# A change to a kernel

A Trainium2 kernel in Tile. Each change is traced through the code before it is run; then its result is given, and at the end why.

## The inputs

From the reference program:

~~~python
D_MODEL = 1024
BATCH = 1
SEQ = 256
DEPTH = 2
GRID_W = 64
CTX_LEN = 256
EPS = 1e-6
GLA_HEADS = 4
GLA_DK = 64
GLA_DV = 128
GLA_GATE_RANK = 16
GLA_GATE_NORM = 16.0
GLA_CHUNK = 64
MLA_HEADS = 4
MLA_NOPE = 128
MLA_ROPE = 64
MLA_V = 128
MLA_Q_RANK = 256
MLA_KV_RANK = 128
MLA_SCALE = (MLA_NOPE + MLA_ROPE) ** -0.5
ROPE_BASE = 10000.0
Q_BLOCK = 128
GLA_QK_W = GLA_HEADS * GLA_DK
GLA_V_W = GLA_HEADS * GLA_DV
MLA_V_W = MLA_HEADS * MLA_V
D_MIX = GLA_V_W + MLA_V_W
IN_PARTS = (('gla_q', GLA_QK_W), ('gla_k', GLA_QK_W), ('gla_v', GLA_V_W),
            ('gla_gf', GLA_GATE_RANK), ('gla_gb', GLA_GATE_RANK), ('gla_r', GLA_V_W),
            ('mla_cq', MLA_Q_RANK), ('mla_ckv', MLA_KV_RANK), ('mla_kr', MLA_ROPE))
D_IN = sum(w for _, w in IN_PARTS)
ALL_PARTS = tuple(n for n, _ in IN_PARTS)
CTX_STATE_PARTS = ('gla_k', 'gla_v', 'gla_gf', 'gla_gb', 'mla_ckv', 'mla_kr')
D_FF_DENSE = 2816
N_EXPERTS = 8
TOP_K = 2
D_FF_EXPERT = 3584
N_MOE = DEPTH // 2
def setup_inputs(seed: int = 0) -> dict:
    key = jax.random.key(seed)
    ks = iter(jax.random.split(key, 32))
    nrm = lambda shape, scale: jax.random.normal(next(ks), shape, jnp.float32) * scale
    gain = lambda shape: 1.0 + 0.02 * jax.random.normal(next(ks), shape, jnp.float32)
    D = D_MODEL
    return {
        'x': nrm((BATCH, SEQ, D), 1.0),
        'c': nrm((BATCH, D), 1.0),
        'ctx': nrm((BATCH, CTX_LEN, D), 1.0),
        'c_ctx': nrm((D,), 1.0),
        'w_mod': nrm((DEPTH, D, 6 * D), 0.5 * D ** -0.5),
        'b_mod': nrm((DEPTH, 6 * D), 0.02),
        'ln1_g': gain((DEPTH, D)),
        'ln2_g': gain((DEPTH, D)),
        'w_in': nrm((DEPTH, D, D_IN), D ** -0.5),
        'w_gla_g2': nrm((DEPTH, 2, GLA_GATE_RANK, GLA_QK_W), GLA_GATE_RANK ** -0.5),
        'b_gla_g2': nrm((DEPTH, 2, GLA_QK_W), 0.1),
        'gla_norm_g': gain((DEPTH, GLA_DV)),
        'mla_q_norm_g': gain((DEPTH, MLA_Q_RANK)),
        'w_uq': nrm((DEPTH, MLA_Q_RANK, MLA_HEADS * (MLA_NOPE + MLA_ROPE)), MLA_Q_RANK ** -0.5),
        'mla_kv_norm_g': gain((DEPTH, MLA_KV_RANK)),
        'w_ukv': nrm((DEPTH, MLA_KV_RANK, MLA_HEADS * (MLA_NOPE + MLA_V)), MLA_KV_RANK ** -0.5),
        'w_out': nrm((DEPTH, D_MIX, D), D_MIX ** -0.5),
        'ffn_w_gate': nrm((N_DENSE, D, D_FF_DENSE), D ** -0.5),
        'ffn_w_up': nrm((N_DENSE, D, D_FF_DENSE), D ** -0.5),
        'ffn_w_down': nrm((N_DENSE, D_FF_DENSE, D), D_FF_DENSE ** -0.5),
        'router_w': nrm((N_MOE, D, N_EXPERTS), D ** -0.5),
        'exp_w_gate': nrm((N_MOE, N_EXPERTS, D, D_FF_EXPERT), D ** -0.5),
        'exp_w_up': nrm((N_MOE, N_EXPERTS, D, D_FF_EXPERT), D ** -0.5),
        'exp_w_down': nrm((N_MOE, N_EXPERTS, D_FF_EXPERT, D), D_FF_EXPERT ** -0.5),
        'final_norm_g': gain((D,)),
    }
def setup_inputs(seed=0):
    import zlib
    import numpy as np
    out = dict(_drawn_inputs(seed))
    spreads = {}
    factors = {'ln1_g': 4.993,
     'ln2_g': 4.263,
     'b_gla_g2': 4.007,
     'gla_norm_g': 6.498,
     'mla_q_norm_g': 8.0,
     'mla_kv_norm_g': 8.0,
     'final_norm_g': 2.855}
    for name, (base, spread) in spreads.items():
        noise = np.random.default_rng([zlib.crc32(name.encode()), seed]).standard_normal(out[name].shape)
        drawn = base * np.exp(spread * noise) if base else spread * noise
        out[name] = jnp.asarray(drawn.astype(out[name].dtype))
    for name, factor in factors.items():
        out[name] = (out[name] * factor).astype(out[name].dtype)
    return out
~~~

## The kernel

This version passes the check below. Parts that the changes do not touch are left out, as marked.

~~~python
from contextlib import ExitStack
import numpy as np
import concourse.bass as bass
import concourse.tile as tile
from concourse import mybir
from concourse._compat import with_exitstack
F32 = mybir.dt.float32
F32R = mybir.dt.float32r
U8 = mybir.dt.uint8
U32 = mybir.dt.uint32
I32 = mybir.dt.int32
AF = mybir.ActivationFunctionType
ALU = mybir.AluOpType
AX = mybir.AxisListType
PSUM = bass.MemoryType.PSUM
P = 128
KD = 8
# ... lines 18 to 20 left out
SCALE = 192.0 ** -0.5
FT0 = 22
PARTS = [(0, 8), (8, 8), (16, 6)]
NE = 8
NCH = 7
# ... lines 26 to 32 stand in the diff
@with_exitstack
def backbone(ctx: ExitStack, tc: tile.TileContext, io, out, dbg=None, upto="all"):
    nc = tc.nc
    dbg = dbg or {}
    def dump(name, ap):
        if name in dbg:
            nc.sync.dma_start(dbg[name], ap)
    def pool(stack, name, bufs=1, **kw):
        return stack.enter_context(tc.tile_pool(name=name, bufs=bufs, reuse_waits="tile", **kw))
    cst = pool(ctx, "cst")
    hm = pool(ctx, "hm")
    xp = pool(ctx, "xp")
    ps = pool(ctx, "ps", space=PSUM)
    dram = pool(ctx, "dram", space=bass.MemoryType.DRAM)
    def bank(name, tag="pj"):
        return ps.tile([P, 512], F32, tag=tag, name=name, bufs=2)
    def log_exp_set():
        tc.keep_in_program_order(nc.scalar.preload_act_table_set(LOGEXP))
# ... lines 51 to 55 left out
    ident = cf[:, C_ID:C_ID + P]
# ... lines 57 to 69 left out
    sg = cst.tile([P, 16], F32, name="sg")
    def log_sigmoid(o, x):
        nc.scalar.activation(o, x, AF.Abs)
        nc.scalar.activation(o, o, AF.Exp, scale=-1.0)
        nc.scalar.activation(o, o, AF.Ln, bias=one)
# ... lines 75 to 79 left out
    def mm3(o, ah, al, bh, bl, first, last):
        nc.tensor.matmul(o, ah, bh, start=first, stop=False)
        nc.tensor.matmul(o, ah, bl, start=False, stop=False)
        pe_last[:] = [nc.tensor.matmul(o, al, bh, start=False, stop=last).ins]
    def split(src, hi, lo, eng=None):
        nc.scalar.activation(hi, src, AF.Copy)
        (eng or nc.vector).tensor_sub(lo, src, hi.bitcast(F32))
    def rstd_of(ms, n, tp, tag, preload=False):
# ... lines 88 to 110 left out
    def token_rs(st_, tp, tag, preload=False):
# ... lines 112 to 126 left out
    def x_rs(st_, r, tp, tag, preload=False):
# ... lines 128 to 143 left out
        hi = [hm.tile([P, 4, 512], F32R, tag="hi", name=f"{name}hi{i}", bufs=2) for i in range(2)]
        lo = [hm.tile([P, 4, 512], F32R, tag="lo", name=f"{name}lo{i}", bufs=2) for i in range(2)]
        def at(tiles):
            get = lambda k: tiles[k // 4][:, k % 4]
            get.whole = tiles
            return get
        return at(hi), at(lo)
    def modulated(xT, n, rs, a, b, hi, lo, tp, tag, ks=range(KD)):
# ... lines 152 to 166 left out
    right = ExitStack()
    mraw, pe_last = [], []
# ... lines 169 to 173 left out
        return stream.tile(shape, F32, tag="raw", name=name, bufs=2)
    def w_split(src, n, name, eng=None, shape=None):
        hi = stream.tile([P, KD, P], F32R, tag="whi", name=f"{name}h", bufs=2)[:, :n]
        lo = stream.tile([P, KD, P], F32R, tag="wlo", name=f"{name}l", bufs=2)[:, :n]
# ... lines 178 to 194 left out
    def mod_group(chunks, src=None, tag="pj"):
# ... lines 196 to 217 left out
    def mod_chunks(layer, groups, src=None):
# ... lines 219 to 221 left out
        for _ in steps:
# ... lines 223 to 229 left out
    start = boot.enter_context(tc.tile_pool(name="start", bufs=6, side=SIDE_R, reuse_waits="tile"))
    x_rs(x_sums(xT, "l0", lambda k: start.tile([P, 512], F32, tag="sq", name=f"sq0{k}", bufs=2)), rs0, start, "l0")
    drain(mod_group([(0, 0), (0, 2)], start, "t2"))
# ... lines 233 to 241 left out
        raw = tp.tile([P, G_KM], F32, tag="gcr", name="gcr", bufs=1)
        nc.sync.dma_start(raw, io["gcst"][:, G_TM:G_KM])
        nc.gpsimd.tensor_copy(tmr.rearrange("p a b -> p (a b)"), raw)
        raw = tp.tile([P, G_KM], F32, tag="gcr", name="gcr2", bufs=1)[:, :G_END - G_KM]
# ... lines 246 to 248 left out
    def layer_mix(layer, xT, x_src, fill, end, begun=None):
        ctx_on = layer == 0
        NQ = 512 if ctx_on else 256
        with ExitStack() as ll:
# ... lines 253 to 265 left out
                def cut(p_, i):
                    hi, lo = w_split(w_first[p_][:, :, 4 * i:4 * i + 4], KD, f"w0_{p_}{i}", shape=dict(j=2))
                    return [(hi[:, j], lo[:, j]) for j in range(2)]
# ... lines 269 to 359 left out
            if layer == 0:
                nc.sync.dma_start(cf[:, C_ONE:], io["cst"][:, C_ONE:])
                with tc.tile_pool(name="gcr", bufs=1, reuse_waits="tile") as gcr:
# ... lines 363 to 504 left out
    def hi_lo(tp, hi_tag, lo_tag, n, name, lo_tp=None):
# ... lines 506 to 517 left out
        nxt = queries(0)
# ... lines 519 to 536 left out
                    mx = tmp.tile([P, 4], F32, tag="mx", name=f"mx{layer}_{h}{q}", bufs=3)
# ... lines 538 to 556 left out
    def gla_states(layer, g1, tmp, kq, vt, kc, w2):
# ... lines 558 to 601 left out
        S = {(3, 0): pst[:, 2, :, 0], (2, 1): pst[:, 3, :, 1]}
# ... lines 603 to 612 left out
    def gla_tile(layer, t, g1, tmp, kq, vt, S, ghi, glo, cross):
# ... lines 614 to 616 left out
        for p_ in range(2):
# ... lines 618 to 640 left out
            for hh in range(2):
# ... lines 642 to 650 left out
                at = g1.tile([P, 64], F32, tag="at", name=f"at{tag}{hh}", bufs=4)
# ... lines 652 to 658 left out
                for d in range(2):
                    if (t, d) in S:
                        nc.tensor.matmul(oo, kz[r, 6 + d], S[t, d][r, p_], start=first, stop=False)
                        first = False
# ... lines 663 to 671 left out
        def done(go, mhi, mlo):
            tr = bank(f"tr{layer}_{t}", "t2")
# ... lines 674 to 680 left out
    def ffn(xT):
        with ExitStack() as ll:
            fm = ll.enter_context(tc.tile_pool(name="fm", bufs=4, reuse_waits="tile"))
            a2, sh2, g2 = scales(0, 1)
# ... lines 685 to 691 left out
            tmp = pool(ll, "ftmp")
            drain(mod_group([(0, 10), (0, 11), (1, 0), (1, 1)], fm))
            steps = mod_chunks(1, ((2, 3, 4, 5), (6, 7, 10, 11)), fm)
            for k0, nk in PARTS:
                ghi = fp.tile([P, KD, 512], F32R, tag="ghi", name=f"ghi{k0}")
                glo = fp.tile([P, KD, 512], F32R, tag="glo", name=f"glo{k0}")
                for t in range(nk):
                    raw = raw_tile([P, 2, KD, P], f"rg{k0 + t}")
                    nc.sync.dma_start(raw, io["w_gu"][k0 + t])
                    oo = []
                    for i in range(2):
                        hi, lo = w_split(raw[:, i], KD, f"g{k0 + t}{i}")
# ... lines 704 to 712 left out
                for t in range(KD):
# ... lines 714 to 716 left out
                    hi, lo = w_split(raw[:, t % 2, :nk], nk, f"d{k0}_{t}")
# ... lines 718 to 720 left out
                    for s in range(2):
                        w = slice(256 * s, 256 * s + 256)
                        nc.vector.scalar_tensor_tensor(xT[:, t, w], y[:, w], g2[:, t, s:s + 1], xT[:, t, w],
                                                       op0=ALU.mult, op1=ALU.add)
            sq = [hm.tile([P, 4, 512], F32, tag="lo", name=f"sq1{i}", bufs=2) for i in range(2)]
            log_exp_set()
            rs = x_rs(x_sums(xT, "l1", lambda k: sq[k // 4][:, k % 4]), glc.tile([P, 512], F32, name="rs1"), tmp, "l1")
            drain(mod_group([(1, 8), (1, 9)], fm, "t1"))
        dump("x1", xT)
        return rs
    def open_moe():
        a2, sh2, g2 = scales(1, 1)
        tok = pool(right, "tok", side=SIDE_R)
        mraw.append(right.enter_context(tc.tile_pool(name="mraw", bufs=8, side=SIDE_R, reuse_waits="tile")))
        x = tok.tile([P, 2, 1024], F32, name="xtok")
        mc = tok.tile([P, M_END], F32, name="mc")
        nc.sync.dma_start(mc, io["mcst"])
        wr = tok.tile([P, KD, 32], F32, name="wr")
        nc.sync.dma_start(wr, io["w_r"])
        wsh = tok.tile([P, KD, NE], F32, name="wsh")
        nc.vector.tensor_mul(wsh, wr[:, :, :NE], sh2[:, :, 0:1].to_broadcast([P, KD, NE]))
        csum = tok.tile([P, NE], F32, name="csum")
        nc.vector.tensor_reduce(csum, wsh.rearrange("p k e -> p e k"), axis=AX.X, op=ALU.add)
        nc.vector.tensor_mul(wr, wr, a2[:, :, 0:1].to_broadcast([P, KD, 32]))
        lc = bank("lc", "t2")
# ... lines 746 to 757 left out
        def each(xT, k):
# ... lines 759 to 761 left out
            kk = 0 if solo else k % 2
# ... lines 763 to 777 left out
    def moe(xT):
        mr = mraw[0]
        with ExitStack() as ll:
            mp = pool(ll, "moe")
            tmp = pool(ll, "mtmp")
            x, mc, lg, a2, sh2, g2 = (moe_in[n] for n in ("x", "mc", "lg", "a2", "sh2", "g2"))
# ... lines 784 to 789 left out
            rooted = moe_in["exp"]
# ... lines 791 to 801 left out
            thi, tlo = tx[:, 0], tx[:, 1]
            for t in range(2):
                nc.scalar.activation(thi[:, t], x[:, t], AF.Copy, scale=rs[:, t:t + 1])
            mx = mp.tile([P, 2, 8], F32, name="mx")
# ... lines 806 to 811 left out
            oh = mp.tile([P, 2, 2, 8], F32, name="oh")
# ... lines 813 to 817 left out
            ones = cf[:, C_ONE:C_ONE + P]
            nc.tensor.matmul(pp[:, 0:16], mc[:, M_TRI:M_TRI + P], msel.rearrange("p t e -> p (t e)"), start=True, stop=False)
            nc.tensor.matmul(pp[:, 8:16], ones, msel[:, 0, :], start=False, stop=True)
            pos = mp.tile([P, 2, 8], F32, name="pos")
            nc.vector.scalar_tensor_tensor(pos, pp[:, :16].rearrange("p (t e) -> p t e", t=2), 1.0, msel,
                                           op0=ALU.add, op1=ALU.mult)
            dump("pos", pos)
            with tc.issue_after(ready):
                for t in range(2):
# ... lines 827 to 1064 stand in the diff
                    junk = mp.tile([P, 512], F32, tag="sg", name=f"junk{n}{t}", bufs=2)
                    nc.scalar.activation(junk, x[:, t, 512 * n:512 * n + 512], AF.Square, scale=1.0 / 32,
                                         accum_out=fs[:, t, n:n + 1])
            res = hm.tile([P, 2, 1024], F32, tag="lo", name="res", bufs=2)
            for t in range(2):
                nc.vector.scalar_tensor_tensor(res[:, t], x[:, t], -0.5, lnrow, op0=ALU.mult, op1=ALU.mult)
            rs = token_rstd(2, fs, "o")
# ... lines 1072 to 1089 left out
    nc.sync.dma_start(spill, xT[:, :, :256])
    xT = layer_mix(1, xT, spill, iter(()), open_moe, begun)
    if xT is None:
        pre.close()
        return
# ... lines 1095 to 1100 stand in the diff
    c = np.zeros((P, C_END), f)
    i = np.arange(P)
    c[i, C_ID + i] = 1
    j = i % 64
    jj = j % 32
    part = np.where(jj < 16, i + 16, i - 16)
    c[part, C_PERM + i] = np.where(jj < 16, -1, 1)
# ... lines 1108 to 1110 left out
    t = np.arange(256)
    pos = np.where((j < 32)[:, None], (t // 64)[None], (t % 64)[None]).astype(f)
    ang = (pos * inv[j % 16][:, None]).astype(f)
    c[:, C_COS:C_COS + 256] = np.cos(ang)
    c[:, C_SIN:C_SIN + 256] = np.sin(ang)
    c[:, C_M256:C_M256 + 32] = 1.0 / 256
    c[:, C_M128:C_M128 + 32] = 1.0 / 128
# ... lines 1118 to 1124 stand in the diff
    tq, tk = np.zeros((P, 2, NLEV, 64), f), np.zeros((P, 2, NLEV, 64), f)
    for lv, b in enumerate(BS):
        n, j = np.arange(64) // b, np.arange(64) % b
        ref = (2 * b * n + b)[None]
        lft, rgt = ref - b + j[None], ref + j[None]
# ... lines 1130 to 1140 left out
def layout(x, c, ctx, c_ctx, w_mod, b_mod, ln1_g, ln2_g, w_in, w_gla_g2, b_gla_g2, gla_norm_g,
# ... lines 1142 to 1146 left out
    rows = [b_mod.reshape(96, P), ln1_g.reshape(16, P), ln2_g.reshape(16, P), final_norm_g.reshape(8, P),
# ... lines 1148 to 1168 left out
    ukv = w_ukv.reshape(2, P, 4, 2, P)
    r["w_ukv"] = a(np.stack([ukv[:, :, :, 0].transpose(0, 3, 2, 1), ukv[:, :, :, 1]], 2))
    r["w_out"] = a(w_out.reshape(2, KD, P, 4, 2, P).transpose(0, 3, 2, 4, 1, 5))
    gu = np.stack([ffn_w_gate[0], ffn_w_up[0]], 0)
    r["w_gu"] = a(gu.reshape(2, KD, P, FT0, P).transpose(3, 2, 0, 1, 4))
    r["w_d"] = a(ffn_w_down[0].reshape(FT0, P, 4, 2, P).transpose(2, 1, 3, 0, 4))
# ... lines 1175 to 1183 stand in the diff
    nc = _bacc.Bacc("TRN2", target_bir_lowering=False, num_devices=1)
    io = {n: nc.dram_tensor(f"in_{n}", v.shape, mybir.dt.from_np(v.dtype), kind="ExternalInput").ap()
          for n, v in arrays.items()}
    out = nc.dram_tensor("out_0", (P, 2, 1024), F32, kind="ExternalOutput").ap()
    dbg = {n: nc.dram_tensor(f"dbg_{n}", s, F32, kind="ExternalOutput").ap() for n, s in (dbg_shapes or {}).items()}
    with tile.TileContext(nc) as tc:
        backbone(tc, io, out, dbg, upto)
# ... lines 1191 to 1198 left out
~~~

## The check

Each version is built for the chip and then run in the instruction-level simulator with its race detector on. The run must end, and the outputs must be finite and agree with the reference within bounds. A version can fail by a data race, a semaphore race, a deadlock, NaN or inf, wrong values, a read of memory that it has not written, or a refusal by the build. The simulator fills memory that was never written with NaN and refuses most reads of bytes that still belong to an earlier tile. Tile gives a tile its slot at its first write; tiles of one tag take their slots in the order in which the code first writes them, while other ready work may be reordered; a deadlock over slots is found when the kernel is built. The race detector takes semaphore waits and drains, with what follows from them, as order. Queue order serves between TensorE's matmuls and transposes, except in the row-tile case below; on another engine it does not order a compute instruction's write after an earlier compute instruction's read, whatever the distance. It also counts as data races, when nothing orders them, two engines on one PSUM bank and 32-partition quadrant, reads included; two matmuls from different row tiles of one tiling mode into one bank and quadrant; and two Pool instructions in which different Q7 cores both read or both write the same 16 partitions, the cores being counted from each operand's start partition. A wait on an engine's compute instruction covers its earlier compute instructions. Most reads of SBUF or PSUM bytes last written under another tensor's name are refused, padding included.

## Change 1, to the kernel above

~~~diff
--- before.py
+++ after.py
@@ -26,7 +26,8 @@
 LOGEXP = "natural_log_exp_and_others"
 (C_O32, C_ID, C_BC, C_ONE, C_S32, C_M256, C_M128, C_PERM, C_DUP, C_DUPS, C_COS, C_SIN, C_END) = (
     0, 32, 160, 672, 800, 832, 864, 896, 1024, 1152, 1280, 1536, 1792)
-M_TRI, M_IOTA, M_FOLD, M_END = 0, 128, 392, 400
+M_TRI, M_IOTA, M_FOLD, M_END = 0, 128, 488, 496
+NS, MORE = 96, 2
 V_BM, V_LN1, V_LN2, V_FIN, V_GLA, V_QN, V_KVN, V_C, V_END = 0, 96, 112, 128, 136, 138, 142, 144, 160
 G_TM, G_KM, G_MK, G_END = 0, 1920, 2176, 2560
 Q_W, K_W, E_W = 64 * NLEV, 64 * (NLEV - 1), 960
@@ -827,238 +828,251 @@
                     nc.vector.scalar_tensor_tensor(tlo[:, t], x[:, t], rs[:, t:t + 1], thi[:, t].bitcast(F32),
                                                    op0=ALU.mult, op1=ALU.subtract)
             one_up = M_IOTA + 1
-            iota = mc[:, one_up:one_up + P]
-            def sel_tile(name):
-                return mp.tile([P, 2, 2, P], F32R, tag="sel", name=name, bufs=2)
-            def sel_t_tile(name):
-                return mp.tile([P, 256], F32R, tag="selT", name=name, bufs=2)
-            wsl = mp.tile([P, NE], F32, name="wsl")
+            iota = mc[:, one_up:one_up + NS]
+            xsp = pool(ll, "xsp")
+            zp = pool(ll, "zp")
+            mr2 = pool(ll, "mraw2", bufs=MORE)
+            rot = [0]
+            def load(src, name):
+                n = rot[0] % (12 + MORE)
+                rot[0] += 1
+                if n < 8:
+                    raw = mr.tile([P, 2048], F32, tag="mraw", name=name)
+                elif n < 12:
+                    raw = hm.tile([P, 2048], F32, tag=("hi", "lo")[n // 2 % 2], name=name, bufs=2)
+                else:
+                    raw = mr2.tile([P, 2048], F32, tag="mraw", name=name)
+                nc.sync.dma_start(raw, src)
+                return raw
+            def zeroed(shape, name, tp, dt=F32, **kw):
+                z = tp.tile(shape, dt, name=name, **kw)
+                (nc.vector if tp is ps else nc.gpsimd).memset(z.bitcast(F32), 0.0)
+                return z
+            T, Tt = (zeroed([P, 512], n, ps, tag="t0", bufs=2) for n in ("T", "Tt"))
+            Y, Y3 = (zeroed([P, 512], n, ps, tag="t1", bufs=2) for n in ("Y", "Y3"))
+            sc2 = zeroed([P, 2, 256], "sc2", zp, F32R)
+            sc3 = zeroed([P, 4, 256], "sc3", zp, F32R)
             def select(e):
-                sel = sel_tile(f"sel{e}")
+                sel = xsp.tile([P, 2, 2, NS], F32R, tag="sel", name=f"sel{e}", bufs=2)
                 for i in range(2):
                     for t in range(2):
                         nc.vector.tensor_scalar(sel[:, t, i, :], iota, pos[:, t, e + i:e + i + 1], None, op0=ALU.is_equal)
                 return sel
-            def select_t(e, sel):
-                o = bank(f"st{e}", "t2")
-                for t in range(2):
-                    nc.tensor.transpose(o[:, t * P:t * P + P], sel[:, t, :].bitcast(F32), ident)
-                for t in range(2):
-                    nc.tensor.matmul(o[:, 256:264], sel[:, t, :].bitcast(F32), comb[:, t, :], start=t == 0, stop=t == 1)
-                sel_t = sel_t_tile(f"selT{e}")
-                nc.scalar.activation(sel_t, o[:, :256], AF.Copy)
-                nc.vector.tensor_copy(wsl[:, e:e + 1], o[:, 256 + e:257 + e])
-                return sel_t
-            def gather(sl, n, tag):
-                xhi = hm.tile([P, KD, 256], F32R, tag="hi", name=f"xhi{tag}", bufs=2)
-                xlo = hm.tile([P, KD, 256], F32R, tag="lo", name=f"xlo{tag}", bufs=2)
+            def gather_pair(e):
+                sel = select(e)
+                xs = xsp.tile([P, KD, 2, NS], F32, tag="xs", name=f"xs{e}", bufs=2)
                 for k in range(KD):
-                    o = bank(f"gx{tag}_{k}", "t2")[:, :n]
+                    o = bank(f"gx{e}_{k}", "t2")[:, :2 * NS]
                     for i, src in enumerate((thi, tlo)):
                         for t in range(2):
-                            nc.tensor.matmul(o, src[:, t, k * P:k * P + P], sl(t), start=i + t == 0, stop=i + t == 2)
-                    f = mp.tile([P, 512], F32, tag="sg", name=f"gf{tag}_{k}", bufs=2)[:, :n]
-                    nc.scalar.activation(xhi[:, k, :n], o, AF.Identity, bias=sh2[:, k, 0:1], scale=a2[:, k, 0:1])
-                    nc.scalar.activation(f, o, AF.Identity, bias=sh2[:, k, 0:1], scale=a2[:, k, 0:1])
-                    nc.vector.tensor_sub(xlo[:, k, :n], f, xhi[:, k, :n].bitcast(F32))
-                return xhi, xlo
-            def gather_pair(e):
-                sel = select(e)
-                return sel, gather(lambda t: sel[:, t, :, :], 256, f"{e}")
-            def esplit(src, name, eng=None):
-                hi = mp.tile([P, 1024], F32R, tag="ehi", name=f"{name}h", bufs=4)
-                lo = mp.tile([P, 1024], F32R, tag="elo", name=f"{name}l", bufs=4)
-                if len(src.shape) == 3:
-                    split(src, *(v.rearrange("p (k c) -> p k c", c=src.shape[2]) for v in (hi, lo)), eng)
-                else:
-                    split(src, hi, lo, eng)
-                return hi, lo
-            def load(src, shape, name):
-                raw = mr.tile(shape, F32, tag="mraw", name=name)
-                nc.sync.dma_start(raw, src)
-                return raw
-            def expert(tag, wg, wu, wd, xhi, xlo, xs, w_slot, sel_t):
-                y, hid = [], {}
-                def gate_up(c, i):
-                    o = bank(f"eg{tag}_{c}{i}", f"t{i}")
-                    w_ = (wg, wu)[i]
-                    for half in range(2):
-                        if tag == "0" and c == 2 and 2 * i + half < len(early):
-                            raw = early[2 * i + half]
-                        else:
-                            raw = load(w_(c, half), [P, 4, 512], f"r{tag}_{c}{i}{half}")
-                        for q in range(2):
-                            n = raw.shape[1] // 2
-                            src = raw[:, n * q:n * q + n, :]
-                            hi, lo = esplit(src if n == 4 else src.rearrange("p k f -> p (k f)"), f"e{tag}_{c}{i}{half}{q}",
-                                            nc.gpsimd if tag == "0" and c + i == 0 else None)
-                            for kk in range(2):
-                                k = 4 * half + 2 * q + kk
-                                w = slice(kk * 512, kk * 512 + 512)
-                                mm3(o, xhi[:, k, xs], xlo[:, k, xs], hi[:, w], lo[:, w], k == 0, k == KD - 1)
-                    if i == 0:
-                        hid[c] = o
-                        return
-                    s = mp.tile([P, 512], F32, tag="sg", name=f"sg{tag}_{c}", bufs=2)
-                    tc.keep_in_program_order(nc.scalar.activation(s, hid[c], AF.Silu))
-                    hid[c] = o, s
-                def gated(c):
-                    o, s = hid[c]
-                    tc.keep_in_program_order(nc.vector.tensor_mul(s, o, s))
-                    hid[c] = s
-                def turn(c):
-                    tr = bank(f"tr{tag}_{c}", "t2")
-                    for f in range(4):
-                        nc.tensor.transpose(tr[:, f * P:f * P + P], hid[c][:, f * P:f * P + P], ident)
-                    hh = mp.tile([P, 512], F32R, tag="hh", name=f"hh{tag}_{c}", bufs=2)
-                    hl = mp.tile([P, 512], F32R, tag="hl", name=f"hl{tag}_{c}", bufs=2)
-                    tc.keep_in_program_order(nc.scalar.activation(hh, tr, AF.Copy))
-                    tc.keep_in_program_order(nc.vector.tensor_sub(hl, tr, hh.bitcast(F32)))
-                    hid[c] = hh, hl
-                def down(c):
-                    if c == 0:
-                        y.extend(bank(f"ye{tag}{n}") for n in range(2))
-                    hh, hl = hid.pop(c)
-                    for half in range(2):
-                        raw = load(wd(c, half), [P, 2, 1024], f"d{tag}_{c}{half}")
-                        for q in range(2):
-                            f = 2 * half + q
-                            hi, lo = esplit(raw[:, q, :], f"d{tag}_{c}{f}")
-                            fs = slice(f * P, f * P + P)
-                            for n in range(2):
-                                w = slice(512 * n, 512 * n + 512)
-                                mm3(y[n], hh[:, fs], hl[:, fs], hi[:, w], lo[:, w],
-                                    c == 0 and f == 0, c == NCH - 1 and f == 3)
-                def scatter():
-                    yhi, ylo = yhl[:, 0], yhl[:, 1]
-                    fs = [yfg[:, 0, n] for n in range(2)]
-                    for n, f in enumerate(fs):
-                        if tag == f"{NE - 1}":
-                            nc.vector.scalar_tensor_tensor(f, y[n], w_slot, g2row[:, n], op0=ALU.mult, op1=ALU.mult)
-                        else:
-                            nc.scalar.activation(f, y[n], AF.Copy, scale=w_slot)
-                            nc.gpsimd.tensor_mul(f, f, g2row[:, n])
-                    yield
-                    for n, f in enumerate(fs):
-                        split(f, yhi[:, n, :], ylo[:, n, :])
-                    for n in range(2):
-                        yield
-                        for t in range(2):
-                            o = bank(f"sc{tag}_{n}{t}", "t2")
-                            for i, src in enumerate((yhi, ylo)):
-                                nc.tensor.matmul(o, sel_t[:, t * P:t * P + P], src[:, n, :], start=i == 0, stop=i == 1)
-                            w = slice(512 * n, 512 * n + 512)
-                            tc.keep_in_program_order(nc.vector.tensor_add(x[:, t, w], o, x[:, t, w]))
-                return gate_up, gated, turn, down, scatter
-            def run(first, n, make):
-                last, tail = None, iter(())
-                nxt = make(first)
-                for e in range(first, first + n):
-                    gate_up, gated = (cur := nxt)[:2]
-                    for c in range(NCH):
-                        with tc.issue_after(rooted) if n > 1 and e + c == 0 else ExitStack():
-                            gate_up(c, 0)
-                        next(tail, None)
-                        if last:
-                            last[0](last[2])
-                        gate_up(c, 1)
-                        next(tail, None)
-                        final = e == first + n - 1 and c == NCH - 1
-                        if final:
-                            gated(c)
-                        if last:
-                            last[1](last[2])
-                            if last[2] == NCH - 1:
-                                tail = last[3]()
-                                next(tail)
-                        if not final:
-                            gated(c)
-                        last = *cur[2:4], c, cur[4]
-                        if c == NCH - 3 and e + 1 < first + n:
-                            nxt = make(e + 1)
-                cur[2](NCH - 1)
-                cur[3](NCH - 1)
-                for _ in cur[4]():
-                    pass
-            early = []
-            for h in range(4):
-                if h < 2:
-                    raw = hm.tile([P, 4, 512], F32, tag=("hi", "lo")[h], name=f"early{h}", bufs=2)
-                else:
-                    raw = mp.tile([P, 4, 512], F32, tag="yy", name=f"early{h}", bufs=2)
-                nc.sync.dma_start(raw, io[("w_eg", "w_eu")[h // 2]][0, 2, h % 2])
-                early.append(raw)
-            yhl = mp.tile([P, 2, 2, 512], F32R, tag="yy", name="yhl", bufs=2)
-            yfg = mp.tile([P, 2, 2, 512], F32, tag="yy", name="yfg", bufs=2)
-            g2row = yfg[:, 1]
+                            nc.tensor.matmul(o, src[:, t, k * P:k * P + P], sel[:, t].rearrange("p i s -> p (i s)"),
+                                             start=i + t == 0, stop=i + t == 2)
+                    nc.scalar.activation(xs[:, k].rearrange("p i s -> p (i s)"), o, AF.Identity, bias=sh2[:, k, 0:1],
+                                         scale=a2[:, k, 0:1])
+                return sel, xs
+            wts = mp.tile([P, 4, 2], F32, name="wts")
+            comb = mp.tile([P, 2, 8], F32, name="comb")
+            def weigh():
+                nc.vector.tensor_sub(wts[:, 0], mx[:, :, 1], mx[:, :, 0])
+                nc.scalar.activation(wts[:, 0], wts[:, 0], AF.Exp)
+                nc.vector.tensor_scalar(wts[:, 1], wts[:, 0], 1.0, None, op0=ALU.add)
+                nc.vector.reciprocal(wts[:, 2], wts[:, 1])
+                nc.vector.tensor_mul(wts[:, 3], wts[:, 0], wts[:, 2])
+                for t in range(2):
+                    nc.vector.tensor_scalar(comb[:, t, :], oh[:, t, 0, :], wts[:, 2, t:t + 1], None, op0=ALU.mult)
+                    nc.vector.scalar_tensor_tensor(comb[:, t, :], oh[:, t, 1, :], wts[:, 3, t:t + 1], comb[:, t, :],
+                                                   op0=ALU.mult, op1=ALU.add)
             xs0 = gather_pair(0)
-            wts = mp.tile([P, 4, 2], F32, name="wts")
-            nc.vector.tensor_sub(wts[:, 0], mx[:, :, 1], mx[:, :, 0])
-            nc.scalar.activation(wts[:, 0], wts[:, 0], AF.Exp)
-            nc.vector.tensor_scalar(wts[:, 1], wts[:, 0], 1.0, None, op0=ALU.add)
-            nc.vector.reciprocal(wts[:, 2], wts[:, 1])
-            nc.vector.tensor_mul(wts[:, 3], wts[:, 0], wts[:, 2])
-            comb = mp.tile([P, 2, 8], F32, name="comb")
-            for t in range(2):
-                nc.vector.tensor_scalar(comb[:, t, :], oh[:, t, 0, :], wts[:, 2, t:t + 1], None, op0=ALU.mult)
-                nc.vector.scalar_tensor_tensor(comb[:, t, :], oh[:, t, 1, :], wts[:, 3, t:t + 1], comb[:, t, :],
-                                               op0=ALU.mult, op1=ALU.add)
-            dump("comb", comb)
-            cmax = mp.tile([P, 1], F32, name="cmax")
+            weigh()
             count = bank("count", "t2")
             for t in range(2):
                 nc.tensor.matmul(count[:, :NE], ones, msel[:, t, :], start=t == 0, stop=t == 1)
+            cmax = mp.tile([P, 1], F32, name="cmax")
             nc.vector.reduce_max(cmax, count[:, :NE], axis=AX.X)
             cint = mp.tile([P, 1], I32, name="cint")
             nc.vector.tensor_copy(cint, cmax)
-            pair = {0: xs0}
+            def turned(e, sel):
+                i = e % 2
+                w = xsp.tile([P, 2], F32, tag="wsl", name=f"wsl{e}", bufs=2)
+                for part, n, dst, s in ((0, 2, sc2, slice(0, 64)), (1, 4, sc3, slice(64, NS))):
+                    o = bank(f"st{e}{part}", "t2")
+                    m = P // n
+                    for q in range(n):
+                        rows = slice(m * q, m * q + m)
+                        for t in range(2):
+                            v = sel[:, t, i, s].bitcast(F32)
+                            nc.tensor.matmul(o[rows, t * P:t * P + P], v, ident, start=True, stop=True)
+                        for t in range(2):
+                            v = sel[:, t, i, s].bitcast(F32)
+                            nc.tensor.matmul(o[rows, 256:264], v, comb[:, t, :], start=t == 0, stop=t == 1)
+                    for q in range(n):
+                        rows = slice(m * q, m * q + m)
+                        nc.vector.tensor_copy(dst[rows, q, :], o[rows, :256])
+                    nc.vector.tensor_copy(w[:, part:part + 1], o[:, 256 + e:257 + e])
+                return w
+            g2row = [mp.tile([P, 512 // (1 + i)], F32, name=f"g2row{i}") for i in range(2)]
             def gate_rows():
-                for n in range(2):
-                    o = bank(f"g2r{n}", "t2")
-                    for q in range(4):
-                        k = 4 * n + q
-                        dg = mp.tile([P, P], F32, tag="dg", name=f"dg{k}", bufs=2)
+                for part, n in ((0, 2), (1, 4)):
+                    o = bank(f"g2r{part}", "t2")
+                    m = P // n
+                    for k in range(KD):
+                        dg = mp.tile([P, P], F32, tag="dg", name=f"dg{part}{k}", bufs=2)
                         nc.vector.tensor_scalar(dg, ident, g2[:, k, 0:1], None, op0=ALU.mult)
-                        nc.tensor.matmul(o[:, q * P:q * P + P], ones, dg, start=True, stop=True)
-                    nc.scalar.activation(g2row[:, n], o, AF.Copy)
-            def make(e):
-                if e == 1:
-                    gate_rows()
-                if e % 2 == 0 and e:
-                    pair[0] = gather_pair(e)
-                sel, (xhi, xlo) = pair[0]
-                sel_t = select_t(e, sel[:, :, e % 2])
-                xs = slice((e % 2) * P, (e % 2) * P + P)
-                return expert(f"{e}", lambda c, h: io["w_eg"][e, c, h], lambda c, h: io["w_eu"][e, c, h],
-                              lambda c, h: io["w_ed"][e, c, h], xhi, xlo, xs, wsl[:, e:e + 1], sel_t)
-            run(0, NE, make)
+                        q, j = k // (KD // n), k % (KD // n)
+                        nc.tensor.matmul(o[m * q:m * q + m, j * P:j * P + P], ones[:, :m], dg, start=True, stop=True)
+                    nc.scalar.activation(g2row[part], o[:, :512 // (1 + part)], AF.Copy)
+            def scatter(e, w):
+                i = e % 2
+                parts = []
+                for part, src in ((0, Y), (1, Y3[:, :256])):
+                    n = src.shape[1]
+                    f = mp.tile([P, 512], F32, tag="f", name=f"yf{e}{part}", bufs=1)[:, :n]
+                    nc.vector.scalar_tensor_tensor(f, src, w[:, part:part + 1], g2row[part], op0=ALU.mult, op1=ALU.mult)
+                    hi, lo = (mp.tile([P, n], F32R, tag=f"y{v}{part}", name=f"y{v}{e}{part}", bufs=1) for v in "hl")
+                    split(f, hi, lo)
+                    parts.append((hi, lo))
+                yield
+                for dh in range(2):
+                    for t in range(2):
+                        o = bank(f"sc{e}_{dh}{t}", "t2")
+                        for n, v in enumerate(parts[0]):
+                            nc.tensor.matmul(o, sc2[:, dh, t * P:t * P + P], v, start=n == 0, stop=False)
+                        for q in range(2):
+                            for n, v in enumerate(parts[1]):
+                                nc.tensor.matmul(o[:, 256 * q:256 * q + 256], sc3[:, 2 * dh + q, t * P:t * P + P], v,
+                                                 start=False, stop=n == 1, skip_group_check=True)
+                        w_ = slice(512 * dh, 512 * dh + 512)
+                        nc.vector.tensor_add(x[:, t, w_], o, x[:, t, w_])
+                    yield
+            def width(p):
+                return 512 if p < 3 else 256
+            def maybe(e, work):
+                work()
+            def gate_up(e, p, xs):
+                i, N = e % 2, width(p)
+                G, U = bank(f"G{e}{p}"), bank(f"U{e}{p}")
+                n_t, nk = (4, 2) if p < 3 else (2, 4)
+                for half in range(2):
+                    held = []
+                    for kt in range(half * n_t // 2, (half + 1) * n_t // 2):
+                        at = 4 * p + kt
+                        pair = []
+                        for src, o, s in (("w_eg", G, "g"), ("w_eu", U, "u")):
+                            raw = load(io[src][e, at], f"r{s}{e}_{at}").rearrange("p (k h f) -> p k h f", k=nk, h=2)
+                            pair.append(raw)
+                            for kk in range(nk):
+                                k = nk * kt + kk
+                                for h in range(2):
+                                    nc.tensor.matmul(o[64 * h:64 * h + 64, :N], xs[:, k, i, 0:64], raw[:, kk, h],
+                                                     start=k == 0, stop=k == KD - 1)
+                        held.append((kt, pair))
+                    def third():
+                        for kt, pair in held:
+                            for kk in range(nk):
+                                k = nk * kt + kk
+                                for j in range(4):
+                                    nc.tensor.matmul(T[32 * j:32 * j + 32, :N], xs[:, k, i, 64:NS], pair[j // 2][:, kk, j % 2],
+                                                     start=k == 0, stop=k == KD - 1)
+                    maybe(e, third)
+                s = mp.tile([P, 512], F32, tag="s", name=f"s{e}{p}", bufs=2)[:, :N]
+                tc.keep_in_program_order(nc.scalar.activation(s, G[:, :N], AF.Silu))
+                s3 = mp.tile([P, 512], F32, tag="s3", name=f"s3{e}{p}", bufs=2)[:, :N]
+                nc.vector.tensor_mul(s, U[:, :N], s)
+                nc.vector.tensor_copy(s3, T[:, :N])
+                return s, s3
+            def turn(e, p, hid):
+                N = width(p)
+                s, s3 = hid
+                tr = bank(f"tr{e}{p}", "t2")[:, :N]
+                for j in range(N // P):
+                    nc.tensor.transpose(tr[:, j * P:j * P + P], s[:, j * P:j * P + P], ident)
+                ht = mp.tile([P, 512], F32, tag="ht", name=f"ht{e}{p}", bufs=2)[:, :N]
+                nc.scalar.activation(ht, tr, AF.Copy)
+                def turn3():
+                    for j in range(N // P):
+                        nc.tensor.transpose(Tt[:, j * P:j * P + P], s3[:, j * P:j * P + P], ident)
+                h3 = mp.tile([P, 4, 2, 32], F32, tag="h3", name=f"h3{e}{p}", bufs=2)[:, :N // P]
+                def gated3():
+                    t3 = Tt[:, :N].rearrange("p (j g c s) -> p j g c s", g=2, c=2, s=32)
+                    sg3 = mp.tile([P, 4, 2, 32], F32, tag="sg3", name=f"sg3{e}{p}", bufs=1)[:, :N // P]
+                    tc.keep_in_program_order(nc.scalar.activation(sg3, t3[:, :, 0], AF.Silu))
+                    nc.vector.tensor_mul(h3, t3[:, :, 1], sg3)
+                return ht.rearrange("p (j c s) -> p j c s", c=2, s=64), h3, turn3, gated3
+            def down(e, p, ht, h3):
+                nj = width(p) // P
+                held = []
+                for q in range(nj):
+                    at = 4 * p + q
+                    raw = load(io["w_ed"][e, at], f"d{e}_{at}").rearrange("p (f d) -> p f d", f=2)
+                    held.append(raw)
+                    for v in range(2):
+                        f = 2 * q + v
+                        for dh in range(2):
+                            nc.tensor.matmul(Y[64 * dh:64 * dh + 64], ht[:, f % nj, f // nj], raw[:, v, 512 * dh:512 * dh + 512],
+                                             start=p + f == 0, stop=p == 3 and f == 3)
+                def third():
+                    for q, raw in enumerate(held):
+                        for v in range(2):
+                            f = 2 * q + v
+                            for j in range(4):
+                                nc.tensor.matmul(Y3[32 * j:32 * j + 32, :256], h3[:, f % nj, f // nj],
+                                                 raw[:, v, 256 * j:256 * j + 256], start=p + f == 0, stop=p == 3 and f == 3)
+                return third
+            def run_main():
+                pair, last, tail = {0: xs0}, None, iter(())
+                weights = {}
+                def finish(e):
+                    t_ = scatter(e, weights[e])
+                    next(t_)
+                    return t_
+                for e in range(NE):
+                    sel, xs = pair[e // 2]
+                    for p in range(4):
+                        hid = gate_up(e, p, xs)
+                        for _ in tail:
+                            pass
+                        if p == 2:
+                            weights[e] = turned(e, sel)
+                            if e == 0:
+                                gate_rows()
+                        before = last
+                        third = down(*before[:2], *before[2]) if before else None
+                        ht, h3, turn3, gated3 = turn(e, p, hid)
+                        def both():
+                            if third:
+                                third()
+                            turn3()
+                        maybe2(before[0] if before else None, third, e, turn3)
+                        gated3()
+                        last = (e, p, (ht, h3))
+                        if before and before[1] == 3:
+                            tail = finish(before[0])
+                        if p == 2 and e % 2 and e + 1 < NE:
+                            pair[e // 2 + 1] = gather_pair(e + 1)
+                third = down(*last[:2], *last[2])
+                maybe(NE - 1, third)
+                for _ in finish(NE - 1):
+                    pass
+            def maybe2(e0, third, e1, turn3):
+                if e0 is None:
+                    maybe(e1, turn3)
+                elif e0 == e1:
+                    def both():
+                        third()
+                        turn3()
+                    maybe(e1, both)
+                else:
+                    maybe(e0, third)
+                    maybe(e1, turn3)
+            run_main()
             log_exp_set()
             lnrow = hm.tile([P, 1024], F32, tag="hi", name="lnrow", bufs=2)
             nc.sync.dma_start(lnrow, io["ln_row"])
             many = nc.values_load(cint[0:1, 0:1], min_val=0, max_val=256)
-            with tc.If(many > P):
-                with tc.For_i(0, NE, 1) as ev:
-                    pc = tmp.tile([P, 4], F32, tag="pc", name="pc")
-                    for t in range(2):
-                        nc.vector.tensor_copy(pc[:, t:t + 1], pos[:, t, bass.ds(ev, 1)])
-                        nc.vector.tensor_copy(pc[:, 2 + t:3 + t], comb[:, t, bass.ds(ev, 1)])
-                    s2 = sel_tile("selg")[:, :, 0, :]
-                    sel_t = sel_t_tile("selTg")
-                    o = bank("s2t", "t2")
-                    for t in range(2):
-                        nc.vector.tensor_scalar(s2[:, t, :], mc[:, one_up + P:one_up + 2 * P], pc[:, t:t + 1], None,
-                                                op0=ALU.is_equal)
-                        nc.tensor.transpose(o[:, t * P:t * P + P], s2[:, t, :].bitcast(F32), ident)
-                    for t in range(2):
-                        nc.tensor.matmul(o[:, 256:257], s2[:, t, :].bitcast(F32), pc[:, 2 + t:3 + t],
-                                         start=t == 0, stop=t == 1)
-                    nc.scalar.activation(sel_t, o[:, :256], AF.Copy)
-                    nc.vector.tensor_copy(wsl[:, 0:1], o[:, 256:257])
-                    xhi, xlo = gather(lambda t: s2[:, t, :], P, "g")
-                    at = lambda n: (lambda c, h: io[n][bass.ds(ev, 1), c, h].rearrange("o p k f -> p (o k) f"))
-                    run(0, 1, lambda e: expert("g", at("w_eg"), at("w_eu"), at("w_ed"), xhi, xlo, slice(0, P),
-                                               wsl[:, 0:1], sel_t))
-                log_exp_set()
+            for lo_, hi_ in ((NS, NS + P), (NS + P, 256)):
+                with tc.If(many > lo_):
+                    overflow(tc, nc, lo_, dict(locals(), ps_bank=bank, mm3=mm3, split=split, io=io))
+                    log_exp_set()
             fs = mp.tile([P, 2, 2], F32, name="fs")
             for n in range(2):
                 for t in range(2):
@@ -1095,6 +1109,106 @@
     pre.close()
     moe(xT)
     right.close()
+def overflow(tc, nc, first, v):
+    mc, pos, comb, x, thi, tlo, io, mr = (v[n] for n in ("mc", "pos", "comb", "x", "thi", "tlo", "io", "mr"))
+    a2, sh2, g2, ident, ones, bank, mm3, split = (
+        v[n] for n in ("a2", "sh2", "g2", "ident", "ones", "ps_bank", "mm3", "split"))
+    one_up = M_IOTA + 1 + first
+    with tc.tile_pool(name=f"ov{first}", bufs=1, reuse_waits="tile") as op, tc.For_i(0, NE, 1) as ev:
+        pc = op.tile([P, 4], F32, name="pc")
+        for t in range(2):
+            nc.vector.tensor_copy(pc[:, t:t + 1], pos[:, t, bass.ds(ev, 1)])
+            nc.vector.tensor_copy(pc[:, 2 + t:3 + t], comb[:, t, bass.ds(ev, 1)])
+        sel = op.tile([P, 2, P], F32R, name="ovsel")
+        sel_t = op.tile([P, 256], F32R, name="ovselT")
+        w_slot = op.tile([P, 1], F32, name="ovw")
+        o = bank("s2t", "t2")
+        for t in range(2):
+            nc.vector.tensor_scalar(sel[:, t, :], mc[:, one_up:one_up + P], pc[:, t:t + 1], None, op0=ALU.is_equal)
+            nc.tensor.transpose(o[:, t * P:t * P + P], sel[:, t, :].bitcast(F32), ident)
+        for t in range(2):
+            nc.tensor.matmul(o[:, 256:257], sel[:, t, :].bitcast(F32), pc[:, 2 + t:3 + t], start=t == 0, stop=t == 1)
+        nc.scalar.activation(sel_t, o[:, :256], AF.Copy)
+        nc.vector.tensor_copy(w_slot, o[:, 256:257])
+        xhi = op.tile([P, KD, P], F32R, name="ovxhi")
+        xlo = op.tile([P, KD, P], F32R, name="ovxlo")
+        for k in range(KD):
+            o = bank(f"ovgx{k}", "t2")[:, :P]
+            for i, src in enumerate((thi, tlo)):
+                for t in range(2):
+                    nc.tensor.matmul(o, src[:, t, k * P:k * P + P], sel[:, t, :], start=i + t == 0, stop=i + t == 2)
+            f = op.tile([P, 512], F32, tag="sg", name=f"ovgf{k}", bufs=2)[:, :P]
+            nc.scalar.activation(xhi[:, k], o, AF.Identity, bias=sh2[:, k, 0:1], scale=a2[:, k, 0:1])
+            nc.scalar.activation(f, o, AF.Identity, bias=sh2[:, k, 0:1], scale=a2[:, k, 0:1])
+            nc.vector.tensor_sub(xlo[:, k], f, xhi[:, k].bitcast(F32))
+        def cut(src, name):
+            hi = op.tile([P, 1024], F32R, tag="ehi", name=f"{name}h", bufs=2)
+            lo = op.tile([P, 1024], F32R, tag="elo", name=f"{name}l", bufs=2)
+            split(src, *(w.rearrange("p (k c) -> p k c", c=src.shape[2]) for w in (hi, lo)))
+            return hi, lo
+        def weights(n, at, width=None):
+            src = io[n][bass.ds(ev, 1), at].rearrange("o p c -> p (o c)")
+            if width is None:
+                return src
+            return src.rearrange("p (k h f) -> p k h f", k=2, h=2)[:, :, width]
+        y = [bank(f"ovy{n}") for n in range(2)]
+        for c in range(NCH):
+            oo = []
+            for i, n in enumerate(("w_eg", "w_eu")):
+                o = bank(f"oveg{c}{i}", f"t{i}")
+                for half in range(2):
+                    raw = op.tile([P, 4, 512], F32, tag="raw", name=f"ovr{c}{i}{half}", bufs=3)
+                    if c < NCH - 1:
+                        for q in range(2):
+                            nc.sync.dma_start(raw[:, 2 * q:2 * q + 2], weights(n, 4 * (c // 2) + 2 * half + q, c % 2))
+                    else:
+                        nc.sync.dma_start(raw.rearrange("p k f -> p (k f)"), weights(n, 12 + half))
+                    for q in range(2):
+                        hi, lo = cut(raw[:, 2 * q:2 * q + 2], f"ov{c}{i}{half}{q}")
+                        for kk in range(2):
+                            k = 4 * half + 2 * q + kk
+                            w = slice(kk * 512, kk * 512 + 512)
+                            mm3(o, xhi[:, k], xlo[:, k], hi[:, w], lo[:, w], k == 0, k == KD - 1)
+                oo.append(o)
+            s = op.tile([P, 512], F32, tag="sg", name=f"ovs{c}", bufs=2)
+            nc.scalar.activation(s, oo[0], AF.Silu)
+            nc.vector.tensor_mul(s, oo[1], s)
+            tr = bank(f"ovtr{c}", "t2")
+            for f in range(4):
+                nc.tensor.transpose(tr[:, f * P:f * P + P], s[:, f * P:f * P + P], ident)
+            hh = op.tile([P, 512], F32R, tag="hh", name=f"ovhh{c}", bufs=2)
+            hl = op.tile([P, 512], F32R, tag="hl", name=f"ovhl{c}", bufs=2)
+            split(tr, hh, hl)
+            for half in range(2):
+                raw = op.tile([P, 2, 1024], F32, tag="raw", name=f"ovd{c}{half}", bufs=3)
+                nc.sync.dma_start(raw.rearrange("p f d -> p (f d)"), weights("w_ed", 2 * c + half))
+                for q in range(2):
+                    f = 2 * half + q
+                    hi, lo = cut(raw[:, q:q + 1, :], f"ovd{c}{f}")
+                    fs = slice(f * P, f * P + P)
+                    for n in range(2):
+                        w = slice(512 * n, 512 * n + 512)
+                        mm3(y[n], hh[:, fs], hl[:, fs], hi[:, w], lo[:, w], c + f == 0, c == NCH - 1 and f == 3)
+        g2row = op.tile([P, 2, 512], F32, name="ovg2")
+        for n in range(2):
+            o = bank(f"ovg{n}", "t2")
+            for q in range(4):
+                dg = op.tile([P, P], F32, tag="dg", name=f"ovdg{n}{q}", bufs=2)
+                nc.vector.tensor_scalar(dg, ident, g2[:, 4 * n + q, 0:1], None, op0=ALU.mult)
+                nc.tensor.matmul(o[:, q * P:q * P + P], ones, dg, start=True, stop=True)
+            nc.scalar.activation(g2row[:, n], o, AF.Copy)
+        for n in range(2):
+            f = op.tile([P, 512], F32, tag="sg", name=f"ovyf{n}", bufs=2)
+            nc.vector.scalar_tensor_tensor(f, y[n], w_slot, g2row[:, n], op0=ALU.mult, op1=ALU.mult)
+            yh = op.tile([P, 512], F32R, tag="hh", name=f"ovyh{n}", bufs=2)
+            yl = op.tile([P, 512], F32R, tag="hl", name=f"ovyl{n}", bufs=2)
+            split(f, yh, yl)
+            for t in range(2):
+                o = bank(f"ovsc{n}{t}", "t2")
+                for i, src in enumerate((yh, yl)):
+                    nc.tensor.matmul(o, sel_t[:, t * P:t * P + P], src, start=i == 0, stop=i == 1)
+                w = slice(512 * n, 512 * n + 512)
+                nc.vector.tensor_add(x[:, t, w], o, x[:, t, w])
 SIDE_R = "right"
 def constants():
     f = np.float32
@@ -1118,7 +1232,7 @@
     c[:, C_O32:C_O32 + 32] = 1.0 / 1024
     for q in range(4):
         c[32 * q, C_BC + P * q:C_BC + P * q + P] = 1
-    m = np.concatenate([i[:, None] < i[None], np.broadcast_to(np.arange(264), (P, 264)), (i % 32)[:, None] == np.arange(NE)[None]], 1)
+    m = np.concatenate([i[:, None] < i[None], np.broadcast_to(np.arange(360), (P, 360)), (i % 32)[:, None] == np.arange(NE)[None]], 1)
     c[:, C_S32:C_S32 + 32] = 1.0 / 16
     c[:, C_ONE:C_ONE + P] = 1
     s, u = i[:, None], i[None]
@@ -1175,9 +1289,11 @@
     r["w_r"] = np.zeros((P, KD, 32), f)
     r["w_r"][:, :, :NE] = router_w[0].reshape(KD, P, NE).transpose(1, 0, 2)
     for n, w in (("w_eg", exp_w_gate), ("w_eu", exp_w_up)):
-        r[n] = a(w[0].reshape(NE, 2, 4, P, NCH, 512).transpose(0, 4, 1, 3, 2, 5))
+        pairs = w[0][:, :, :3072].reshape(NE, 4, 2, P, 3, 1024).transpose(0, 4, 1, 3, 2, 5).reshape(NE, 12, P, 2048)
+        rest = w[0][:, :, 3072:].reshape(NE, 2, 4, P, 512).transpose(0, 1, 3, 2, 4).reshape(NE, 2, P, 2048)
+        r[n] = a(np.concatenate([pairs, rest], 1))
     r["ln_row"] = a(np.broadcast_to(final_norm_g[None], (P, 1024)))
-    r["w_ed"] = a(exp_w_down[0].reshape(NE, NCH, 2, 2, P, 1024).transpose(0, 1, 2, 4, 3, 5))
+    r["w_ed"] = a(exp_w_down[0].reshape(NE, 14, 2, P, 1024).transpose(0, 1, 3, 2, 4).reshape(NE, 14, P, 2048))
     return r
 def build(arrays, dbg_shapes=None, upto="all"):
     import concourse.bacc as _bacc
~~~

### Trace

1. Hunks, in order.
 - Constants: `M_FOLD` goes to 488 and `M_END` to 496; `NS, MORE = 96, 2` are new.
 - `moe`: new pools `xsp`, `zp` and `mr2` on `ll`. `load` rotates over 14 slots. `T`/`Tt` take tag t0 and `Y`/`Y3` take tag t1. Zeroed `sc2`/`sc3`, new gather, turn, down and scatter. The `yy`, `ehi`, `elo`, `hh`, `hl` and `selT` tiles are gone.
 - Overflow: two `tc.If` blocks call the new `overflow`, which opens its own pool `ov{first}`.
 - Host: iota of 360 values, and new layouts for `w_eg`, `w_eu` and `w_ed`.

2. Constant widths. The row is 128 + 360 + 8 = 496 = `M_END`. The main iota starts at column 129 and holds 1..96. Overflow with first=96 reads columns 225..352, values 97..224. First=224 reads 353..480, below 488. Consistent.

3. Weight layout. For p=0, kt=1, `at` is 1 and holds rows k=2,3 with 1024 columns, which `(k h f)` reads with k=2, h=2, f=512. For p=3, `at` is 12 or 13 with nk=4 and N=256; the host's `rest` is [4,512] per partition, which matches. In `down`, tile 4p+q holds rows 256(4p+q)..; f=2q+v maps to half f//nj and chunk f%nj. At p=3, nj=2 gives f 0..3 and the stop at f==3. Correct.

4. PSUM. Tags pj, t0, t1 and t2 have two banks each, eight in all. `G` gets columns tiled at partitions 0 and 64; `T` at 0, 32, 64 and 96. Does one `start` clear another group's bits? The Trainium skill's page on PSUM limits the clearing to the bank and the quadrants written, and each group owns its quadrants. K is 128 everywhere in the new code, so no two row tiles meet there. In `scatter` the start matmul covers all 512 columns before the 256-column adds, so the bits are set.

5. Third-slot path. The rows of `T` are gate h0, gate h1, up h0, up h1. After the transpose, `"p (j g c s)"` with g=2, c=2, s=32 splits them rightly. `h3[:, f % nj, f // nj]` is the 32-column operand for `Y3[32*j:...]`. `sc3[:, 2 * dh + q]` has non-zero rows only in quadrant 2dh+q, and column 256q of half dh is that quadrant's output. The values hold.

6. Rotation in `load`. Numbers 0..7 go to `mr`, 8 and 9 to hi, 10 and 11 to lo, 12 and 13 to `mr2`. A half of `gate_up` holds four raws at p<3, and `down` holds four until `third`. No load stands between the last held raw and its release, so 14 slots cannot close a cycle.

7. Double buffers. `pair[1] = gather_pair(2)` runs at e=1, p=2, while `xs0` is still read at p=3; two buffers of `xs` and `sel` cover it. `sc2`/`sc3` are rewritten at p=2 of the next expert, after the tail of the previous scatter is drained in p=0. `Y` is read by `finish` before the next expert's first `down` in program order.

8. The zero memset writes `sc2`/`sc3` through `bitcast(F32)`, and the matmul reads F32R. Whether a builder check objects is not shown, and the Trainium skill does not say. Left open.

9. Space. Does `overflow` fit while it runs? Its `with tc.tile_pool(name=f"ov{first}"...)` opens inside the `with ExitStack() as ll` of `moe`: `fs = mp.tile(...)` follows it at the same level. So `mp`, `xsp`, `zp` and `mr2` are still open, and `right` (tok, mraw) closes only after `moe(xT)`.
 Bytes per partition in `ov`:
 - `ovsel` 2·128·4 = 1024; `ovselT` 1024; `ovxhi` and `ovxlo` 4096 each
 - sg 2·2048 = 4096
 - ehi and elo 2·4096 each = 16384
 - raw 3·8192 = 24576
 - hh and hl 2·2048 each = 8192
 - `ovg2` 4096; dg 2·512 = 1024
 The sum is 68608.

10. Bytes held by printed tiles of the open pools:
 - mraw 8·8192 = 65536
 - hm hi and lo, two of 8192 each = 32768
 - `cf` 1792·4 = 7168
 - tok: `xtok` 8192, `mc` 1984, `wr` 1024, `wsh` 256 = 11456
 - `mr2` 2·8192 = 16384
 - xsp: xs 2·6144 = 12288, sel 2·1536 = 3072
 - zp: 2048 + 4096 = 6144
 - mp: s, s3 and ht at 4096 each = 12288; h3 2·1024 = 2048; sg3 1024; f 2048; yh0 and yl0 4096; yh1 and yl1 2048; g2row 2048 + 1024; dg 1024; sg (`junk`) 4096. Together 31744.
 Sum: 65536+32768 = 98304; +7168 = 105472; +11456 = 116928; +16384 = 133312; +15360 = 148672; +6144 = 154816; +31744 = 186560.

11. Total. 186560 + 68608 = 255168 bytes. The Trainium skill's page on SBUF gives 224 KiB = 229376 active per partition, about 208 KiB = 212992 usable. The excess is 42176 bytes over the usable figure and 25792 over the physical one, even before `thi`/`tlo` (2·2·1024·4 = 16384) and the small tiles.

12. Can that total shrink? Could the removed tiles help? They gave back 4096 for sel, 2048 for selT, 32768 for ehi/elo, 16384 for yy and 8192 for hh/hl = 63488, but the new tiles of `moe` take about that much again (12288+3072+6144+16384, and 26624 in mp without sg and dg, is 64512). The old overflow path reused the main path's tags and slots. The new one gets its own 68608 on top. The two `ov` pools are opened one after the other, so only one counts. The side of mraw does not matter, since both sides share one partition. `mr` is unpacked in `overflow` but never used, so raw does not borrow its slots.

13. Names in `overflow`: `dict(locals(), ...)` holds mc, pos, comb, x, thi, tlo, mr, a2, sh2, g2 and ones as locals of `moe`, and ident as a captured name of its nested functions. No name error precedes the allocation.

14. Weighing. The arithmetic of the new main path holds. The open F32R question in step 8 would also be a build matter. The overflow pool is traced at build time whatever `many` turns out to be, and its 68608 bytes do not fit beside the open pools on any schedule. The forecast is that the build refuses the kernel for lack of SBUF space.

Verdict before the run: the build refuses it (chance of passing: 6 in 100).

### Result

The version was refused by the build.

~~~text
ValueError: Not enough space for pool "ov96" with 67.0625 kb per partition, max_allocated=0 in MemoryType.SB. There was 4.65625 kb per partition left
  Pool allocated at kernel.py:1117
  line 1311, in kernel: nc = build(arrays)
  line 1306, in build: backbone(tc, io, out, dbg, upto)
~~~

## Why change 1 failed

Another version passed the same check. Against the failing version:

~~~diff
--- before.py
+++ after.py
@@ -732,7 +732,8 @@
     def open_moe():
         a2, sh2, g2 = scales(1, 1)
         tok = pool(right, "tok", side=SIDE_R)
-        mraw.append(right.enter_context(tc.tile_pool(name="mraw", bufs=8, side=SIDE_R, reuse_waits="tile")))
+        raws = right.enter_context(ExitStack())
+        mraw.extend((raws.enter_context(tc.tile_pool(name="mraw", bufs=8, side=SIDE_R, reuse_waits="tile")), raws))
         x = tok.tile([P, 2, 1024], F32, name="xtok")
         mc = tok.tile([P, M_END], F32, name="mc")
         nc.sync.dma_start(mc, io["mcst"])
@@ -829,9 +830,10 @@
                                                    op0=ALU.mult, op1=ALU.subtract)
             one_up = M_IOTA + 1
             iota = mc[:, one_up:one_up + NS]
-            xsp = pool(ll, "xsp")
-            zp = pool(ll, "zp")
-            mr2 = pool(ll, "mraw2", bufs=MORE)
+            works = ll.enter_context(ExitStack())
+            xsp = pool(works, "xsp")
+            zp = pool(works, "zp")
+            mr2 = pool(works, "mraw2", bufs=MORE)
             rot = [0]
             def load(src, name):
                 n = rot[0] % (12 + MORE)
@@ -935,12 +937,12 @@
                 for dh in range(2):
                     for t in range(2):
                         o = bank(f"sc{e}_{dh}{t}", "t2")
-                        for n, v in enumerate(parts[0]):
-                            nc.tensor.matmul(o, sc2[:, dh, t * P:t * P + P], v, start=n == 0, stop=False)
                         for q in range(2):
+                            w_ = slice(256 * q, 256 * q + 256)
+                            for n, v in enumerate(parts[0]):
+                                nc.tensor.matmul(o[:, w_], sc2[:, dh, t * P:t * P + P], v[:, w_], start=n == 0, stop=False)
                             for n, v in enumerate(parts[1]):
-                                nc.tensor.matmul(o[:, 256 * q:256 * q + 256], sc3[:, 2 * dh + q, t * P:t * P + P], v,
-                                                 start=False, stop=n == 1, skip_group_check=True)
+                                nc.tensor.matmul(o[:, w_], sc3[:, 2 * dh + q, t * P:t * P + P], v, start=False, stop=n == 1)
                         w_ = slice(512 * dh, 512 * dh + 512)
                         nc.vector.tensor_add(x[:, t, w_], o, x[:, t, w_])
                     yield
@@ -1065,6 +1067,8 @@
                     maybe(e0, third)
                     maybe(e1, turn3)
             run_main()
+            works.close()
+            mraw[1].close()
             log_exp_set()
             lnrow = hm.tile([P, 1024], F32, tag="hi", name="lnrow", bufs=2)
             nc.sync.dma_start(lnrow, io["ln_row"])
~~~

`overflow` opens its own pool, `tc.tile_pool(name=f"ov{first}", ...)`, while every pool of `moe` and the right-side `tok` and `mraw` are still open. Its tiles need 68608 bytes for the large ones plus 32 padded bytes each for `pc` and `ovw`. That makes 68672 bytes, the message's 67.0625 kb. Only 4.65625 kb, or 4768 bytes, was left, so 63904 bytes were missing. The pool is opened while tracing the first `tc.If`, so the value of `many` plays no part.

The repair wraps `xsp`, `zp` and `mr2` in `works` and gives `mraw` its own `ExitStack`, then runs `works.close()` and `mraw[1].close()` after `run_main()`. The first frees 15424 + 6144 + 16384 = 37952 bytes, where 15424 is the 15360 of `xs` and `sel` plus two padded `wsl` buffers of 32. The second frees 8 · 8192 = 65536. Together that is 103488 bytes, above the 63904 missing; `works` alone would not be enough. The diff also splits the `scatter` matmuls into 256-column groups and drops `skip_group_check=True`; that changes no SBUF tile and has no part in this refusal. `overflow` unpacks `mr` but never uses it, and the closed pools are not used afterwards, so this is a cure and the check is not silenced. The rule, that a new pool must fit beside all open ones, comes from the message.

On a chip. The build refuses this version, so no program exists and nothing reaches a chip.

The trace in hindsight. The forecast was right. Steps 9 to 11 decided it: the open pools at the call, and a total past the partition. Step 9's "The sum is 68608" leaves out `pc` and `ovw`; the pool is 68672. Step 7's "after the tail of the previous scatter is drained in p=0" is wrong: `tail = finish(before[0])` is set during p=0 and `for _ in tail` drains it at p=1, still before `turned` at p=2, so its conclusion stands. Step 10 was a lower bound from printed tiles, and it left out the printed `wsl` of `xsp` (two padded buffers of 32 bytes). The message's shortfall of 63904 bytes exceeds the 42176 of step 11. Step 8's doubt about the F32R memset is settled, since the passing version keeps those lines.

To carry over. When a rarely taken path moves into a function with its own pool, add that pool's bytes to every pool still open at the call. The build reserves the space whether or not the branch would run.
